# A change to a kernel

A Trainium2 kernel in raw Bass. Each change is traced through the code before it is run; then its result is given, and at the end why.

## The inputs

From the reference program:

~~~python
D_MODEL = 1024
BATCH = 1
SEQ = 512
DEPTH = 2
N_A_LAYERS = DEPTH // 2
N_B_LAYERS = DEPTH - N_A_LAYERS
S5_GROUP = 16
S5_GROUPS = D_MODEL // S5_GROUP
S5_STATE = 64
DT_MIN = 1e-3
DT_MAX = 1e-1
LAMBDA_RE_MAX = -1e-4
HEAD_DIM = 64
N_Q_HEADS = D_MODEL // HEAD_DIM
N_KV_HEADS = 4
Q_PER_KV = N_Q_HEADS // N_KV_HEADS
WINDOW = 128
BLOCK = 128
D_FF = 4 * D_MODEL
NORM_EPS = 1e-5
kernel_name = "yoco_s5_swa_sink_hybrid"
_drawn_inputs = setup_inputs
def setup_inputs(seed: int = 0) -> dict:
    key = jax.random.key(seed)
    ks = jax.random.split(key, 26)
    f32 = jnp.float32
    nrm = lambda k, shape, s: jax.random.normal(k, shape, f32) * s
    G, P, GC, D = S5_GROUPS, S5_STATE, S5_GROUP, D_MODEL
    HQ = N_Q_HEADS * HEAD_DIM
    HKV = N_KV_HEADS * HEAD_DIM
    x = jax.random.normal(ks[0], (BATCH, SEQ, D), f32)
    norm_mix = 1.0 + nrm(ks[1], (DEPTH, D), 0.02)
    norm_mlp = 1.0 + nrm(ks[2], (DEPTH, D), 0.02)
    norm_kv = 1.0 + nrm(ks[3], (D,), 0.02)
    norm_final = 1.0 + nrm(ks[4], (D,), 0.02)
    s5_a_re = -0.5 + nrm(ks[5], (N_A_LAYERS, G, P), 0.01)
    s5_a_im = (jnp.pi * jnp.arange(P, dtype=f32))[None, None, :] + nrm(ks[6], (N_A_LAYERS, G, P), 0.01)
    s5_log_dt = jax.random.uniform(ks[7], (N_A_LAYERS, G), f32, math.log(DT_MIN), math.log(DT_MAX))
    s5_b_re = nrm(ks[8], (N_A_LAYERS, G, P, GC), (2.0 * GC) ** -0.5)
    s5_b_im = nrm(ks[9], (N_A_LAYERS, G, P, GC), (2.0 * GC) ** -0.5)
    s5_c_re = nrm(ks[10], (N_A_LAYERS, G, GC, P), P ** -0.5)
    s5_c_im = nrm(ks[11], (N_A_LAYERS, G, GC, P), P ** -0.5)
    s5_d = nrm(ks[12], (N_A_LAYERS, D), 1.0)
    s5_w_glu = nrm(ks[13], (N_A_LAYERS, D, 2 * D), D ** -0.5)
    s5_b_glu = nrm(ks[14], (N_A_LAYERS, 2 * D), 0.01)
    w_kv = nrm(ks[15], (D, 2 * HKV), D ** -0.5)
    b_kv = nrm(ks[16], (2 * HKV,), 0.01)
    w_q = nrm(ks[17], (N_B_LAYERS, D, HQ), D ** -0.5)
    b_q = nrm(ks[18], (N_B_LAYERS, HQ), 0.01)
    sinks = nrm(ks[19], (N_B_LAYERS, N_Q_HEADS), 0.5)
    w_o = nrm(ks[20], (N_B_LAYERS, HQ, D), HQ ** -0.5)
    b_o = nrm(ks[21], (N_B_LAYERS, D), 0.01)
    w_mlp_in = nrm(ks[22], (DEPTH, D, D_FF), D ** -0.5)
    w_mlp_out = nrm(ks[23], (DEPTH, D_FF, D), D_FF ** -0.5)
    return {"x": x, "norm_mix": norm_mix, "norm_mlp": norm_mlp, "norm_kv": norm_kv,
            "norm_final": norm_final, "s5_a_re": s5_a_re, "s5_a_im": s5_a_im,
            "s5_log_dt": s5_log_dt, "s5_b_re": s5_b_re, "s5_b_im": s5_b_im,
            "s5_c_re": s5_c_re, "s5_c_im": s5_c_im, "s5_d": s5_d, "s5_w_glu": s5_w_glu,
            "s5_b_glu": s5_b_glu, "w_kv": w_kv, "b_kv": b_kv, "w_q": w_q, "b_q": b_q,
            "sinks": sinks, "w_o": w_o, "b_o": b_o, "w_mlp_in": w_mlp_in,
            "w_mlp_out": w_mlp_out}
def setup_inputs(seed=0):
    import zlib
    import numpy as np
    out = dict(_drawn_inputs(seed))
    spreads = {}
    factors = {'norm_mix': 6.371,
     'norm_kv': 8.0,
     'norm_final': 8.074,
     's5_a_re': 64.0,
     's5_b_glu': 8.0,
     'b_kv': 46.775,
     'b_q': 8.0,
     'sinks': 64.0,
     'b_o': 46.278}
    for name, (base, spread) in spreads.items():
        noise = np.random.default_rng([zlib.crc32(name.encode()), seed]).standard_normal(out[name].shape)
        drawn = base * np.exp(spread * noise) if base else spread * noise
        out[name] = __import__('jax').numpy.asarray(drawn.astype(out[name].dtype))
    for name, factor in factors.items():
        out[name] = (out[name] * factor).astype(out[name].dtype)
    return out
~~~

## The kernel

This version passes the check below. Parts that the changes do not touch are left out, as marked.

~~~python
from contextlib import ExitStack
import numpy as np
import concourse.bass as bass
from concourse import mybir
F32 = mybir.dt.float32
F32R = mybir.dt.float32r
ALU = mybir.AluOpType
ACT = mybir.ActivationFunctionType
AX = mybir.AxisListType
P = 128
D = 1024
L = 512
KT = D // P
FF = 4 * D
NB_FF = FF // D
EPS = 1e-5
J = 8
NK = L // J
C = 16
G = D // C
S = 64
GP = G // 2
OCT = 8
NO = G // OCT
OGP = OCT // 2
HD = 64
NQ = 16
NKV = 4
BLK = 128
NBLK = L // BLK
QUADS = 4
LAM_MAX = -1e-4
U_GLU = 0
U_MLP = (U_GLU + 2 * KT, U_GLU + 2 * KT + 2 * NB_FF * KT + 4 + 2 * KT)
U_KV = U_MLP[0] + 2 * NB_FF * KT
U_Q = U_KV + 4
U_O = U_Q + KT
NU = U_MLP[1] + 2 * NB_FF * KT
assert U_O + KT == U_MLP[1] and U_GLU == 0
PRM = {}
_at = 0
# ... lines 42 to 45 left out
N_PRM = _at
N_LAM = PRM["log_dt"][1]
NPOW = (J + 1) + J
CST = {}
# ... lines 50 to 53 left out
N_CST = _at
COL = {}
# ... lines 56 to 60 left out
N_COL = _at
H_MLP = (KT, KT + NB_FF * KT + KT)
H_O = KT + NB_FF * KT
SETUP_EXP, SETUP_PH, SETUP_POW, SETUP_MS = 4, 10, 25, 46
STAT_A = (1, 3, 4, 5)
TWO_PI = 6.283185
PI_ = 3.1415925
ROUND = 1.5 * 2.0 ** 23
def build(nc, panels, xu_d, x_d, prm_d, ddiag_d, cst_d, mask_d, col_d, out_d):
    ctx = ExitStack()
    with ctx:
        def sb(name, shape, dt=F32, where=ctx):
            return where.enter_context(nc.sbuf_tensor(name, shape, dt))
        def sem(name):
            return ctx.enter_context(nc.semaphore(name))
# ... lines 76 to 88 left out
        stat = sb("stat", [P, L])
        scol = sb("scol", [P, NBLK])
        gate_sb = sb("gate_sb", [P, 2])
        t1 = sb("t1", [P, L])
        t2 = sb("t2", [P, 2, L])
        s5 = ExitStack()
        prm = sb("prm", [P, N_PRM], where=s5)
        ddiag = sb("ddiag", [C, 2, GP, C], where=s5)
        small = sb("small", [P, 16, GP], where=s5)
        ph = sb("ph", [P, GP, NPOW], where=s5)
        mag = sb("mag", [P, GP, NPOW], where=s5)
        rnd = sb("rnd", [P, GP, NPOW], where=s5)
        l_im = sb("l_im", [P, GP, NPOW], where=s5)
        l_re = sb("l_re", [P, GP, NPOW], where=s5)
        nl_re = sb("nl_re", [P, GP, J + 1], where=s5)
        nl_im = sb("nl_im", [P, GP, J + 1], where=s5)
        x_re = sb("x_re", [P, GP, J], where=s5)
        x_im = sb("x_im", [P, GP, J], where=s5)
        cosk = sb("cosk", [P, GP, NK], where=s5)
        sink_ = sb("sink_", [P, GP, NK], where=s5)
        phk = t1.rearrange("p (g k) -> p g k", k=NK)
        phr = rstd.rearrange("p (g k) -> p g k", k=NK)
        rstd_u = sb("rstd_u", [P, 2, NK], where=s5)
        p_ri = sb("p_ri", [P, 2, 2, OGP, J, C], where=s5)
        u_sb = sb("u_sb", [P, 2, OCT, NK], where=s5)
        w_k = sb("w_k", [P, 2, OGP, J + 1, C], where=s5)
        w_ri = sb("w_ri", [P, 2, 2, OGP, J + 1, C], where=s5)
        v_ri = sb("v_ri", [P, 2, 2, OGP, P], where=s5)
        k_out = sb("k_out", [C, 2, OGP, P], where=s5)
        p_0 = sb("p_0", [P, 2, OGP, 2, 32], where=s5)
        toep = sb("toep", [P, 2, 2, OGP, P], where=s5)
        decay = sb("decay", [P, 2, 2, OGP, NK], where=s5)
        rc = sb("rc", [P, 2, OGP, NK], where=s5)
        rs = sb("rs", [P, 2, OGP, NK], where=s5)
        rb = sb("rb", [P, 2, OGP, NK], where=s5)
        st = sb("st", [P, 2, 2, OGP, NK + 1], where=s5)
        y_sb = sb("y_sb", [P, 2, OCT * NK], where=s5)
        xy = sb("xy", [P, G, NK], where=s5)
        s5.close()
        hid = sb("hid", [P, 2, 2, KT, L], F32R)
        over = ExitStack()
        act = sb("act", [P, 2, KT, L], F32R, where=over)
        over.close()
        over = ExitStack()
        qT = sb("qT", [P, KT, L], where=over)
        qstage = sb("qstage", [P, 2, 4, BLK], where=over)
        pT = sb("pT", [P, 2, 4, 2, BLK], where=over)
        o_sb = sb("o_sb", [P, 2, 4, HD], where=over)
        fill = sb("fill", [P, 32 * 256 - (KT * L + 2 * 4 * BLK + 2 * 4 * 2 * BLK + 2 * 4 * HD)], where=over)
        kT = sb("kT", [P, 2, BLK + L], where=over)
        v_sb = sb("v_sb", [P, 1 + NBLK, NKV * HD], where=over)
        s_sb = sb("s_sb", [P, 2, 4, 2 * BLK], where=over)
        mask = sb("mask", [P, NBLK, 2 * BLK], where=over)
        mx = sb("mx", [P, 2, 4], where=over)
        negm = sb("negm", [P, 2, 4], where=over)
        sm = sb("sm", [P, 2, 4], where=over)
        es = sb("es", [P, 2, 4], where=over)
        den = sb("den", [P, 2, 4], where=over)
        rden = sb("rden", [P, 2, 4], where=over)
        over.close()
        ps = ctx.enter_context(nc.psum_tensor("ps", [P, 8, 512], F32))
        s_lam, s_prm, s_cst, s_h, s_col, s_mask, s_dd = (sem(n) for n in (
            "lam_in", "prm_in", "cst_in", "h_in", "col_in", "mask_in", "ddiag_in"))
        s_xu = [sem(f"xu_in{c}") for c in range(4)]
        raw_in = [sem("raw_in0"), sem("raw_in1")]
        w_hi_done, w_split = sem("w_hi_done"), sem("w_split")
        unit_done, bank_free = sem("unit_done"), sem("bank_free")
        setup_v, setup_a = sem("setup_v"), sem("setup_a")
        frame_v, frame_a = sem("frame_v"), sem("frame_a")
        sq_ready, sq_used = sem("sq_ready"), sem("sq_used")
        zeroed, passed = sem("zeroed"), sem("passed")
        p_step, p_done, p_copied, w_copied = sem("p_step"), sem("p_done"), sem("p_copied"), sem("w_copied")
        u_step, u_done, u_copied = sem("u_step"), sem("u_done"), sem("u_copied")
        w_step, w_done = sem("w_step"), sem("w_done")
        t_mm, k_mm, b_mm, y_mm = sem("t_mm"), sem("k_mm"), sem("b_mm"), sem("y_mm")
        v_evac, k_evac, k_diag = sem("v_evac"), sem("k_evac"), sem("k_diag")
        b_read, rot, st_done = sem("b_read"), sem("rot"), sem("st_done")
        t_in = [sem("toep_in0"), sem("toep_in1")]
        gelu_done = sem("gelu_done")
        y_evac, y_turned = sem("y_evac"), sem("y_turned")
        y_hi, y_lo = sem("y_hi"), sem("y_lo")
        sig_done, glu_val = sem("sig_done"), sem("glu_val")
        h_added, sq_tmp, sq_acc = sem("h_added"), sem("sq_tmp"), sem("sq_acc")
        n_hi, n_lo = sem("n_hi"), sem("n_lo")
        stat_mm, stat_v, stat_a = sem("stat_mm"), sem("stat_v"), sem("stat_a")
        stat_col_mm, stat_c = sem("stat_col_mm"), sem("stat_c")
        hid_t, hid_sq, hid_hi, hid_lo = sem("hid_t"), sem("hid_sq"), sem("hid_hi"), sem("hid_lo")
        kv_tmp, kv_done, pads = sem("kv_tmp"), sem("kv_done"), sem("pads")
        q_tmp, q_done = sem("q_tmp"), sem("q_done")
        q_staged, s_mm, s_masked, m_step = sem("q_staged"), sem("s_mm"), sem("s_masked"), sem("m_step")
        p_exp, es_done, den_done, rden_done = sem("p_exp"), sem("es_done"), sem("den_done"), sem("rden_done")
        pt_mm, pt_v, pt_a = sem("pt_mm"), sem("pt_v"), sem("pt_a")
        o_mm, o_norm, ot_mm, ot_hi, ot_lo = sem("o_mm"), sem("o_norm"), sem("ot_mm"), sem("ot_hi"), sem("ot_lo")
        out_t, out_s = sem("out_tile"), sem("out_stored")
        def wait(eng, s, value):
            if not (isinstance(value, int) and value <= 0):
                eng.wait_ge(s, value)
        def C_(name):
            a, b = CST[name]
            return cst[:, a:b]
        def COLS(name):
            a, b = COL[name]
            return col[:, a:b]
        def PR(name):
            a, b = PRM[name]
            return prm[:, a:b]
        def octets(eng, stages, late=None):
            def step(o, par, c):
                for stage, lag in stages:
                    if lag in ("begin", "end"):
                        if c.get(lag) is not None:
                            stage(c[lag])
                    elif not isinstance(o, int) or 0 <= o - lag < NO:
                        stage(o - lag, (par - lag) % 2)
            for o in range(-2, 2):
                step(o, o, {"begin": 1, "end": 1} if o == 1 else {})
            with eng.Fori(1, NO // 2 - 1) as i:
                step(2 * i, 0, {"begin": i + 1})
                step(2 * i + 1, 1, {"end": i + 1})
            for o in range(NO - 2, NO + 2):
                if o == NO and late:
                    late()
                step(o, o, {})
        def swapped_first(ahead, here):
            def ahead_(o, q):
                if not (isinstance(o, int) and o in (1, 2)):
                    ahead(o, q)
            def here_(o, q):
                here(o, q)
                if isinstance(o, int) and o in (0, 1):
                    ahead(o + 1, 1 - q)
            return [(ahead_, -1), (here_, 0)]
        ident, ones = C_("ident"), C_("ones")
        block = ctx.enter_context(nc.Block())
        @block.sync
        def _(sp):
            sp.dma_start(prm[:, 0:N_LAM], prm_d[:, 0:N_LAM]).then_inc(s_lam, 16)
            sp.dma_start(cst[:], cst_d).then_inc(s_cst, 16)
            for c in range(4):
                part = slice(2 * c * OCT, (2 * c + 2) * OCT)
                sp.dma_start(xy[:, part, :], xu_d[:, part, :]).then_inc(s_xu[c], 16)
            sp.dma_start(prm[:, N_LAM:], prm_d[:, N_LAM:]).then_inc(s_prm, 16)
            sp.dma_start(ddiag[:], ddiag_d).then_inc(s_dd, 16)
            sp.dma_start(col[:], col_d).then_inc(s_col, 16)
            for s in range(2):
                sp.dma_start(raw[:, s, :], panels[s]).then_inc(raw_in[s], 16)
            sp.dma_start(h[:], x_d).then_inc(s_h, 16)
            def toeplitz(o, q):
                wait(sp, k_diag, o + 1)
                wait(sp, zeroed, 3)
                for j in range(J):
                    sp.dma_start(toep[j * C:(j + 1) * C, q, :, :, j * C:].rearrange("p e g n -> p (e g) n"),
                                 k_out[:, :, :, 0:(J - j) * C].rearrange("p e g n -> p (e g) n")
                                 ).then_inc(t_in[q], 16)
            def next_panels():
                for u in (2, 3):
                    wait(sp, w_split, u - 1)
                    sp.dma_start(raw[:, u % 2, :], panels[u]).then_inc(raw_in[u % 2], 16)
            octets(sp, [(toeplitz, 0)], late=next_panels)
            wait(sp, y_lo, KT)
            sp.dma_start(mask[:], mask_d).then_inc(s_mask, 16)
            with sp.Fori(2, NU // 2) as i:
                for s in range(2):
                    sp.wait_ge(w_split, 2 * i + s - 1)
                    sp.sem_inc(passed, 1)
                    sp.dma_start(raw[:, s, :], panels[2 * i + s]).then_inc(raw_in[s], 16)
            for m in range(KT):
                wait(sp, out_t, m + 1)
                sp.dma_start(out_d[m], h[:, m, :]).then_inc(out_s, 16)
            sp.wait_ge(out_s, 16 * KT)
        @block.gpsimd
        def _(pool):
            def gate():
                nc.gpsimd.tensor_tensor(gate_sb[:, 0:1], gate_sb[:, 1:2], gate_sb[:, 1:2], ALU.mult)
            nc.gpsimd.memset(gate_sb[:], 0.0).then_inc(zeroed, 1)
            wait(pool, zeroed, 1)
            nc.gpsimd.memset(st[:], 0.0).then_inc(zeroed, 1)
            nc.gpsimd.memset(toep[:], 0.0).then_inc(zeroed, 1)
            nc.gpsimd.memset(p_0[:], 0.0).then_inc(zeroed, 1)
            def readout(o, q):
                c_re = prm[:, bass.ds(PRM["c_re"][0] + o * OGP * C, OGP * C)].rearrange(
                    "p (g c) -> p g c", c=C).unsqueeze(2).to_broadcast([P, OGP, J + 1, C])
                c_im = prm[:, bass.ds(PRM["c_im"][0] + o * OGP * C, OGP * C)].rearrange(
                    "p (g c) -> p g c", c=C).unsqueeze(2).to_broadcast([P, OGP, J + 1, C])
                def lam(table):
                    return table[:, bass.ds(o * OGP, OGP), 0:J + 1].unsqueeze(3).to_broadcast([P, OGP, J + 1, C])
                wait(pool, w_done, 2 * o)
                gate()
                for i, (c, table) in enumerate(((c_re, l_re), (c_im, nl_im), (c_re, nl_im), (c_im, nl_re))):
                    nc.gpsimd.tensor_tensor(w_tmp[:, i], c, lam(table), ALU.mult).then_inc(w_step, 1)
                pool.wait_ge(w_step, 4 * o + 4)
                wait(pool, k_mm, o)
                wait(pool, w_copied, o)
                wait(pool, st_done, 2 * o - 2)
                gate()
                nc.gpsimd.tensor_tensor(w_k[:], w_tmp[:, 0:3:2], w_tmp[:, 1:4:2], ALU.add).then_inc(w_done, 1)
                r8 = mag[:, bass.ds(o * OGP, OGP), J:J + 1].to_broadcast([P, OGP, NK])
                for ri in range(2):
                    ins = nc.gpsimd.tensor_tensor(decay[:, q, ri], r8,
                                                  C_("keep").unsqueeze(1).to_broadcast([P, OGP, NK]), ALU.mult)
                ins.then_inc(w_done, 1)
            wait(pool, s_cst, 16)
            wait(pool, s_prm, 16)
            wait(pool, setup_v, SETUP_POW)
            wait(pool, setup_a, 3)
            readout(0, 0)
            wait(pool, sq_ready, NO)
            for o in range(NO):
                part = xy[:, o * OCT:(o + 1) * OCT, :]
                nc.gpsimd.tensor_tensor(part, part, PR("g_in")[:, o * OCT:(o + 1) * OCT].unsqueeze(2).to_broadcast(
                    [P, OCT, NK]), ALU.mult).then_inc(u_step, 1)
            readout(1, 1)
            with pool.Fori(1, NO // 2) as i:
                readout(2 * i, 0)
                readout(2 * i + 1, 1)
            wait(pool, w_done, 2 * NO)
            wait(pool, p_done, 2 * NO)
            def split(u, s):
                pool.wait_ge(raw_in[s % 2], 16 * (u // 2 + 1) if isinstance(u, int) else 8 * (u - s) + 16 * (s // 2 + 1))
                wait(pool, unit_done, u - 3)
                gate()
                nc.gpsimd.tensor_scalar(w_hi[:, s, :], raw[:, s % 2, :], 1.0, 0.0, ALU.mult, ALU.add
                                        ).then_inc(w_hi_done, 1)
                pool.wait_ge(w_hi_done, u + 1)
                nc.gpsimd.tensor_tensor(w_lo[:, s, :], raw[:, s % 2, :], w_hi[:, s, :].bitcast(F32),
                                        ALU.subtract).then_inc(w_split, 1)
            for s in range(4):
                split(s, s)
            with pool.Fori(1, NU // 4) as i:
                for s in range(4):
                    split(4 * i + s, s)
        @block.scalar
        def _(a):
            act_fn = nc.scalar.activation
            wait(a, s_lam, 16)
            act_fn(small[:, 0], PR("log_dt"), ACT.Exp).then_inc(setup_a, 1)
            wait(a, setup_v, SETUP_EXP)
            act_fn(small[:, 4], small[:, 3], ACT.Tanh, scale=0.5).then_inc(setup_a, 1)
# ... lines 327 to 329 left out
            act_fn(l_re[:], ph[:], ACT.Sin, scale=PI_).then_inc(setup_a, 1)
            for o in range(NO):
                wait(a, s_xu[o // 2], 16)
                wait(a, sq_used, o - 1)
# ... lines 334 to 337 left out
            def frame(c):
                wait(a, frame_v, 5 * c + 3)
                pairs = bass.ds(8 * c, 8)
                act_fn(sink_[:, pairs], phk[:], ACT.Sin, scale=TWO_PI).then_inc(frame_a, 1)
                act_fn(cosk[:, pairs], phk[:], ACT.Sin, scale=PI_).then_inc(frame_a, 1)
            def copy_u(o, q):
                wait(a, u_done, o + 1)
                wait(a, y_mm, o - 1)
                act_fn(u_sb[:, q].rearrange("p g k -> p (g k)"),
                       xy[:, bass.ds(o * OCT, OCT), :].rearrange("p g k -> p (g k)"), ACT.Copy).then_inc(u_copied, 1)
                if isinstance(o, int) and o == 0:
                    frame(0)
            def copy_w(o, q):
                wait(a, w_done, 2 * o + 1)
                wait(a, y_mm, o - 1)
                act_fn(w_ri[:, q].rearrange("p r g j c -> p (r g j c)"),
                       w_k[:].rearrange("p r g j c -> p (r g j c)"), ACT.Copy).then_inc(w_copied, 1)
            def evacuate_v(o, q):
                wait(a, t_mm, o + 1)
                act_fn(v_ri[:, q].rearrange("p r g n -> p r (g n)"), ps[:, 0:2, :], ACT.Copy).then_inc(v_evac, 1)
            def evacuate_k(o, q):
                wait(a, k_mm, o + 1)
                wait(a, t_in[1 - q], 16 * J * ((o + 1) // 2))
                for e in range(2):
                    act_fn(k_out[:, e].rearrange("p g n -> p (g n)"), ps[32 * e:32 * e + C, 2, :],
                           ACT.Copy).then_inc(k_evac, 1)
            def copy_p(o, q):
                wait(a, p_done, 2 * o + 2)
                wait(a, zeroed, 4)
                wait(a, k_mm, o)
                for e in range(2):
                    r = slice(64 * e, 64 * e + 64)
                    act_fn(p_0[r, :, :, e, 0:C], p_ri[r, q, :, :, J - 1, :], ACT.Copy).then_inc(p_copied, 1)
            y_rows = y_sb[0:NK].rearrange("p a n -> p (a n)")
            def evacuate_y(o, q):
                wait(a, y_mm, o + 1)
                wait(a, y_turned, o)
                for e in range(2):
                    act_fn(y_rows.rearrange("p (j g e c) -> p e g j c", j=J, g=OGP, e=2)[:, e],
                           ps[0:NK, 5 + e, :].rearrange("p (g j c) -> p g j c", j=J, c=C), ACT.Copy).then_inc(y_evac, 1)
            def gelu(o, q):
                wait(a, y_turned, o + 1)
                act_fn(xy[:, bass.ds(o * OCT, OCT), :].rearrange("p g k -> p (g k)"), ps[:, 7, :],
                       ACT.Gelu_apprx_tanh).then_inc(gelu_done, 1)
            ahead, here = swapped_first(evacuate_v, evacuate_k)
            octets(a, [(copy_p, 0), (copy_u, 0), (evacuate_y, 2), ahead, (copy_w, 0), here, (frame, "begin"), (gelu, 2)])
            for o in range(NO):
                wait(a, gelu_done, o + 1)
                act_fn(hid[:, 0, 0, o, :], xy[:, o * OCT:(o + 1) * OCT, :].rearrange("p g k -> p (g k)"),
                       ACT.Copy).then_inc(y_hi, 1)
            def norm_hi(added, m, outs):
                wait(a, h_added, added)
                for g, dst in outs:
                    act_fn(dst[:, 0, bass.ds(m, 1), :].rearrange("p a n -> p (a n)"),
                           h[:, bass.ds(m, 1), :].rearrange("p a n -> p (a n)"),
                           ACT.Copy, scale=col[:, bass.ds(COL[g][0] + m, 1)]).then_inc(n_hi, 1)
            def root(n):
                wait(a, stat_v, 2 * n + 2)
                act_fn(rstd[:], stat[:], ACT.Sqrt).then_inc(stat_a, 1)
# ... lines 397 to 404 left out
            def mlp(layer):
                n0 = H_MLP[layer]
                root(0 if layer == 0 else 2)
                def hidden(b, par):
                    for m in range(KT):
                        n = NB_FF * KT * layer + KT * b + m
                        a.wait_ge(hid_sq, n + 1)
                        act_fn(hid[:, par, 0, m, :], t2[:, m % 2, :], ACT.Copy).then_inc(hid_hi, 1)
# ... lines 413 to 422 left out
            def stage(Q):
                u, n, q = Q // NBLK, Q % NBLK, Q % 2
                wait(a, q_done, 2 * u + 2)
                wait(a, pads, 1)
                wait(a, s_mm, Q - 1)
                for e in range(2):
                    r = slice(64 * e, 64 * e + 64)
                    act_fn(qstage[r, q, e:e + 3:2, :], qT[r, 2 * u:2 * u + 2, bass.ds(n * BLK, BLK)],
                           ACT.Copy, scale=HD ** -0.5).then_inc(q_staged, 1)
            def exps(Q):
                u, n, q = Q // NBLK, Q % NBLK, Q % 2
                a.wait_ge(m_step, 4 * Q + 4)
                act_fn(es[:, q, :], sm[:, q, :], ACT.Exp).then_inc(es_done, 1)
                for i in range(4):
                    act_fn(s_sb[:, q, i, :], s_sb[:, q, i, :], ACT.Exp, bias=negm[:, q, i:i + 1],
                           accum_out=den[:, q, i:i + 1]).then_inc(p_exp, 1)
            def turned(Q):
                u, n, q = Q // NBLK, Q % NBLK, Q % 2
                a.wait_ge(pt_mm, Q + 1)
                act_fn(pT[:, q, 0:2].rearrange("p i b n -> p (i b n)"), ps[:, 4, :], ACT.Copy).then_inc(pt_a, 1)
            def o_hi(Q):
                u, n, q = Q // NBLK, Q % NBLK, Q % 2
                a.wait_ge(ot_mm, Q + 1)
                act_fn(hid[:, 1, 0, 2 * u:2 * u + 2, bass.ds(n * BLK, BLK)],
                       ps[:, 7, q * 256:q * 256 + 256].rearrange("p (t n) -> p t n", t=2),
                       ACT.Copy).then_inc(ot_hi, 1)
            stage(0)
            skewed([(turned, 2), (stage, -1), (o_hi, 3), (exps, 0)])
            with a.Fori(0, KT) as m:
                norm_hi(H_O + 1 + m, m, [("g_mlp1", act)])
            mlp(1)
            root(3)
        @block.vector
        def _(v):
            tt, ts, stt = nc.vector.tensor_tensor, nc.vector.tensor_scalar, nc.vector.scalar_tensor_tensor
            count = [0]
            def link(ins):
                count[0] += 1
                ins.then_inc(setup_v, 1)
                v.wait_ge(setup_v, count[0])
            def sm_(i):
                return small[:, i]
            def turns(dst, tmp):
                link(ts(tmp, dst, ROUND, ROUND, ALU.add, ALU.subtract))
                link(tt(dst, dst, tmp, ALU.subtract))
            nc.vector.memset(acc[:], 0.0).then_inc(sq_acc, 1)
            nc.vector.memset(stat[:], 0.0).then_inc(bank_free, 4)
            wait(v, s_lam, 16)
            wait(v, s_cst, 16)
            re, im = sm_(1), PR("a_im")
            link(ts(re, PR("a_re"), LAM_MAX, None, ALU.min))
            wait(v, setup_a, 1)
            link(tt(sm_(2), im, sm_(0), ALU.mult))
            link(tt(sm_(3), re, sm_(0), ALU.mult))
            power = C_("pow").unsqueeze(1).to_broadcast([P, GP, NPOW])
            link(tt(mag[:], sm_(3).unsqueeze(2).to_broadcast([P, GP, NPOW]), power, ALU.mult))
            assert count[0] == SETUP_EXP
            link(ts(sm_(2), sm_(2), 1.0 / (2.0 * np.pi), None, ALU.mult))
            turns(sm_(2), sm_(5))
            link(tt(ph[:], sm_(2).unsqueeze(2).to_broadcast([P, GP, NPOW]), power, ALU.mult))
            turns(ph[:], rnd[:])
            assert count[0] == SETUP_PH
            link(ts(sm_(6), sm_(2), float(J), None, ALU.mult))
            turns(sm_(6), sm_(5))
            wait(v, setup_a, 5)
            link(ts(sm_(7), sm_(4), -1.0, 1.0, ALU.mult, ALU.add))
            link(nc.vector.reciprocal(sm_(7), sm_(7)))
            link(stt(sm_(7), sm_(4), 2.0, sm_(7), ALU.mult, ALU.mult))
            sh1 = l_re[:, :, 1:2].rearrange("p g a -> p (g a)")
            link(stt(sm_(8), sh1, -2.0, sh1, ALU.mult, ALU.mult))
            link(stt(sm_(9), sm_(8), 1.0, sm_(7), ALU.add, ALU.mult))
            link(tt(sm_(9), sm_(9), sm_(8), ALU.add))
            link(tt(l_re[:], l_re[:], l_re[:], ALU.mult))
            link(ts(l_re[:], l_re[:], -2.0, 1.0, ALU.mult, ALU.add))
            link(tt(l_re[:], l_re[:], mag[:], ALU.mult))
            link(tt(l_im[:], l_im[:], mag[:], ALU.mult))
            link(ts(nl_re[:], l_re[:, :, 0:J + 1], -1.0, None, ALU.mult))
            link(ts(nl_im[:], l_im[:, :, 0:J + 1], -1.0, None, ALU.mult))
            assert count[0] == SETUP_POW
            li1 = l_im[:, :, 1:2].rearrange("p g a -> p (g a)")
            link(tt(sm_(5), re, re, ALU.mult))
            link(tt(sm_(10), im, im, ALU.mult))
            link(tt(sm_(5), sm_(5), sm_(10), ALU.add))
            link(nc.vector.reciprocal(sm_(5), sm_(5)))
            link(tt(sm_(10), sm_(9), re, ALU.mult))
            link(tt(sm_(11), li1, im, ALU.mult))
            link(tt(sm_(10), sm_(10), sm_(11), ALU.add))
            link(tt(sm_(10), sm_(10), sm_(5), ALU.mult))
            link(tt(sm_(12), li1, re, ALU.mult))
            link(tt(sm_(13), sm_(9), im, ALU.mult))
            link(tt(sm_(12), sm_(12), sm_(13), ALU.subtract))
            link(tt(sm_(12), sm_(12), sm_(5), ALU.mult))
            f_re = sm_(10).unsqueeze(2).to_broadcast([P, GP, J])
            f_im = sm_(12).unsqueeze(2).to_broadcast([P, GP, J])
            lr, li = l_re[:, :, J + 1:], l_im[:, :, J + 1:]
            tmp = rnd[:, :, 0:J]
            link(tt(x_re[:], lr, f_re, ALU.mult))
            link(tt(tmp, li, f_im, ALU.mult))
            link(tt(x_re[:], x_re[:], tmp, ALU.subtract))
            link(tt(x_im[:], lr, f_im, ALU.mult))
            link(tt(tmp, li, f_re, ALU.mult))
            link(tt(x_im[:], x_im[:], tmp, ALU.add))
            wait(v, sq_used, NO)
            link(nc.vector.tensor_reduce(rstd_u[:, 0], ps[:, 7, :].rearrange("p (g k) -> p k g", k=NK), AX.X, ALU.add))
            link(ts(rstd_u[:, 0], rstd_u[:, 0], 1.0 / D, EPS, ALU.mult, ALU.add))
            link(nc.vector.reciprocal(rstd_u[:, 1], rstd_u[:, 0]))
            assert count[0] == SETUP_MS
            wait(v, setup_a, 6)
            wait(v, s_dd, 16)
            wait(v, s_prm, 16)
            def frame(c):
                pairs = bass.ds(8 * c, 8)
                wait(v, frame_a, 2 * c)
                tt(phk[:], small[:, 6, pairs].unsqueeze(2).to_broadcast([P, 8, NK]),
                   C_("chunk").unsqueeze(1).to_broadcast([P, 8, NK]), ALU.mult).then_inc(frame_v, 1)
                v.wait_ge(frame_v, 5 * c + 1)
                ts(phr[:], phk[:], ROUND, ROUND, ALU.add, ALU.subtract).then_inc(frame_v, 1)
                v.wait_ge(frame_v, 5 * c + 2)
                tt(phk[:], phk[:], phr[:], ALU.subtract).then_inc(frame_v, 1)
            def frame_end(c):
                pairs = bass.ds(8 * c, 8)
                v.wait_ge(frame_a, 2 * c + 2)
                tt(cosk[:, pairs], cosk[:, pairs], cosk[:, pairs], ALU.mult).then_inc(frame_v, 1)
                v.wait_ge(frame_v, 5 * c + 4)
                ts(cosk[:, pairs], cosk[:, pairs], -2.0, 1.0, ALU.mult, ALU.add).then_inc(frame_v, 1)
            def project(o, q):
                def b(name):
                    return prm[:, bass.ds(PRM[name][0] + o * OGP * C, OGP * C)].rearrange(
                        "p (g c) -> p g c", c=C).unsqueeze(2).to_broadcast([P, OGP, J, C])
                def x(table):
                    return table[:, bass.ds(o * OGP, OGP), :].unsqueeze(3).to_broadcast([P, OGP, J, C])
                wait(v, p_done, 2 * o)
                for i, (bb, xx) in enumerate((("b_re", x_re), ("b_im", x_im), ("b_re", x_im), ("b_im", x_re))):
                    tt(p_tmp[:, i], b(bb), x(xx), ALU.mult).then_inc(p_step, 1)
            def first_frame(o, q):
                if isinstance(o, int) and o == 0:
                    frame(0)
            def project_sum(o, q):
                v.wait_ge(p_step, 4 * o + 4)
                wait(v, t_mm, o - 1)
                wait(v, p_copied, 2 * o - 2)
                tt(p_ri[:, q, 0], p_tmp[:, 0], p_tmp[:, 1], ALU.subtract).then_inc(p_done, 1)
                tt(p_ri[:, q, 1], p_tmp[:, 2], p_tmp[:, 3], ALU.add).then_inc(p_done, 1)
            def inputs(o, q):
                wait(v, u_step, o + 1)
                part = xy[:, bass.ds(o * OCT, OCT), :]
                tt(part, part, rstd_u[:, 0].unsqueeze(1).to_broadcast([P, OCT, NK]), ALU.mult).then_inc(u_done, 1)
            def skip_connection(o):
                wait(v, k_evac, 2 * o + 2)
                tt(k_out[:, :, :, 0:C], k_out[:, :, :, 0:C],
                   ddiag[:, :, bass.ds(o * OGP, OGP), :], ALU.add).then_inc(k_diag, 1)
            def run_states(o, q):
                first = isinstance(o, int) and o == 0
                if first:
                    frame_end(0)
                    skip_connection(o)
                cos = cosk[:, bass.ds(o * OGP, OGP), :].rearrange("p g k -> p (g k)").unsqueeze(1).to_broadcast([P, 2, OGP * NK])
                sin = sink_[:, bass.ds(o * OGP, OGP), :].rearrange("p g k -> p (g k)").unsqueeze(1).to_broadcast([P, 2, OGP * NK])
                def flat(t):
                    return t.rearrange("p r g k -> p r (g k)")
                b = ps[:, 4, :].rearrange("p (r n) -> p r n", r=2)
                if isinstance(o, int) and o % 2 == 0:
                    v.wait_ge(frame_v, 5 * (o // 2) + 5)
                wait(v, st_done, 2 * o)
                wait(v, b_mm, o + 1)
                tt(flat(rc[:]), b, cos, ALU.mult).then_inc(rot, 1)
                tt(flat(rs[:]), b, sin, ALU.mult).then_inc(b_read, 1)
                v.wait_ge(rot, 6 * o + 1)
                v.wait_ge(b_read, o + 1)
                tt(rb[:, 0], rc[:, 0], rs[:, 1], ALU.add).then_inc(rot, 1)
                tt(rb[:, 1], rc[:, 1], rs[:, 0], ALU.subtract).then_inc(rot, 1)
                v.wait_ge(rot, 6 * o + 3)
                v.wait_ge(w_done, 2 * o + 2)
                nc.vector.tensor_tensor_scan(rb[:].rearrange("p r g k -> p (r g k)"),
                                             decay[:, q].rearrange("p r g k -> p (r g k)"),
                                             rb[:].rearrange("p r g k -> p (r g k)"),
                                             0.0, ALU.mult, ALU.add).then_inc(rot, 1)
                v.wait_ge(rot, 6 * o + 4)
                tt(flat(rc[:]), flat(rb[:]), cos, ALU.mult).then_inc(rot, 1)
                tt(flat(rs[:]), flat(rb[:]), sin, ALU.mult).then_inc(rot, 1)
                v.wait_ge(rot, 6 * o + 6)
                wait(v, zeroed, 3)
                wait(v, y_mm, o - 1)
                tt(st[:, q, 0, :, 1:], rc[:, 0], rs[:, 1], ALU.subtract).then_inc(st_done, 1)
                tt(st[:, q, 1, :, 1:], rs[:, 0], rc[:, 1], ALU.add).then_inc(st_done, 1)
                if not first:
                    skip_connection(o)
            octets(v, [(project_sum, -1), (inputs, -1), (first_frame, 0), (frame, "begin"), (project, -2),
                       (run_states, 0),
                       (frame_end, "end")])
            for o in range(NO):
                wait(v, y_hi, o + 1)
                tt(hid[:, 0, 1, o, :], xy[:, o * OCT:(o + 1) * OCT, :].rearrange("p g k -> p (g k)"),
                   hid[:, 0, 0, o, :].bitcast(F32), ALU.subtract).then_inc(y_lo, 1)
            def tile(t, m):
                return t[:, bass.ds(m, 1), :].rearrange("p a n -> p (a n)")
            def normed(added, norm, n_base, m, outs):
                v.wait_ge(h_added, added)
                tt(t1[:], tile(h, m), tile(h, m), ALU.mult).then_inc(sq_tmp, 1)
                v.wait_ge(sq_tmp, norm * KT + m + 1)
                v.wait_ge(sq_acc, norm * (KT + 1) + m + 1)
                tt(acc[:], acc[:], t1[:], ALU.add).then_inc(sq_acc, 1)
                for i, (g, dst) in enumerate(outs):
                    v.wait_ge(n_hi, n_base + i + 1)
                    stt(tile(dst[:, 1], m), tile(h, m), col[:, bass.ds(COL[g][0] + m, 1)],
                        tile(dst[:, 0], m).bitcast(F32), ALU.mult, ALU.subtract).then_inc(n_lo, 1)
            def inverse(n, cols=False):
                wait(v, stat_mm, n + 1)
                if cols:
                    wait(v, stat_col_mm, 1)
                ts(stat[:], ps[:, 7, :], 1.0 / D, EPS, ALU.mult, ALU.add).then_inc(stat_v, 1)
                if cols:
                    ts(scol[:], ps[:, 6, 0:NBLK], 1.0 / D, EPS, ALU.mult, ALU.add).then_inc(stat_c, 1)
                wait(v, stat_v, 2 * n + 1)
                nc.vector.reciprocal(stat[:], stat[:]).then_inc(stat_v, 1)
                nc.vector.memset(acc[:], 0.0).then_inc(sq_acc, 1)
                if cols:
                    v.wait_ge(stat_c, 1)
                    nc.vector.reciprocal(scol[:], scol[:]).then_inc(stat_c, 1)
            wait(v, s_h, 16)
            wait(v, s_col, 16)
            with v.Fori(0, KT // 2) as i:
                for e in range(2):
                    m = 2 * i + e
                    v.wait_ge(sig_done, m + 1)
                    v.wait_ge(sq_acc, m + 1)
                    stt(t1[:], ps[:, 2 * e, :], col[:, bass.ds(COL["b_val"][0] + m, 1)], t2[:, e, :],
                        ALU.add, ALU.mult).then_inc(bank_free, 2)
                    v.wait_ge(bank_free, 4 + 2 * m + 2)
                    hv = tile(h, m).rearrange("p (k j) -> p j k", j=J)
                    tt(hv, t1[:].rearrange("p (j k) -> p j k", j=J), hv, ALU.add).then_inc(h_added, 1)
                    normed(m + 1, 0, m, m, [("g_mlp0", act)])
            def mlp(layer):
                base, n0, norm = U_MLP[layer], H_MLP[layer], 2 * layer
                inverse(norm)
                wait(v, stat_a, STAT_A[norm])
                def hidden(b, par):
                    for m in range(KT):
                        U = base + m + (0 if isinstance(b, int) and b == 0 else 2 * KT * b - KT)
                        n = NB_FF * KT * layer + KT * b + m
                        v.wait_ge(unit_done, U + 1)
                        stt(t1[:], ps[:, m % 4, :], 0.0, rstd[:], ALU.max, ALU.mult).then_inc(bank_free, 1)
                        v.wait_ge(bank_free, 4 + U + 1)
                        tt(t2[:, m % 2, :], t1[:], t1[:], ALU.mult).then_inc(hid_sq, 1)
                        v.wait_ge(hid_hi, n + 1)
                        tt(hid[:, par, 1, m, :], t2[:, m % 2, :], hid[:, par, 0, m, :].bitcast(F32),
                           ALU.subtract).then_inc(hid_lo, 1)
                def output(b, last):
                    U0 = base + 2 * KT * b + (KT if last else 2 * KT)
                    a0 = n0 + KT * b
                    with v.Fori(0, KT // 4) as i:
                        for s in range(4):
                            m = 4 * i + s
                            v.wait_ge(unit_done, U0 + 1 + m)
                            v.wait_ge(h_added, a0 + m)
                            tt(tile(h, m), ps[:, s, :], tile(h, m), ALU.add).then_inc(bank_free, 1)
                            v.wait_ge(bank_free, 4 + U0 + 1 + m)
                            v.sem_inc(h_added, 1)
                            if last and layer == 0:
                                normed(a0 + m + 1, 1, KT + 2 * m, m, [("g_kv", act), ("g_q", hid[:, 0])])
                            elif last:
                                normed(a0 + m + 1, 3, 4 * KT, m, [])
                hidden(0, 0)
                with v.Fori(0, NB_FF // 2 - 1) as i:
                    hidden(2 * i + 1, 1)
                    output(2 * i, False)
                    hidden(2 * i + 2, 0)
                    output(2 * i + 1, False)
                hidden(NB_FF - 1, 1)
                output(NB_FF - 2, False)
                output(NB_FF - 1, True)
            mlp(0)
            inverse(1, cols=True)
            wait(v, stat_a, STAT_A[1])
            nc.vector.memset(kT[:, :, 0:BLK], 0.0).then_inc(pads, 1)
            nc.vector.memset(v_sb[:, 0, :], 0.0).then_inc(pads, 1)
            for t in range(2):
                wait(v, unit_done, U_KV + t + 1)
                wait(v, kv_done, t)
                tt(t1[:], ps[:, t, :], rstd[:], ALU.mult).then_inc(bank_free, 1)
                wait(v, bank_free, 4 + U_KV + t + 1)
                ts(kT[:, t, BLK:], t1[:], COLS("b_k")[:, t:t + 1], None, ALU.add).then_inc(kv_done, 1)
            wait(v, unit_done, U_KV + 4)
            for n in range(NBLK):
                stt(v_sb[:, 1 + n, :], ps[:, 2 + n // 2, (n % 2) * 2 * P:(n % 2 + 1) * 2 * P], rcol[:, n:n + 1],
                    COLS("b_v"), ALU.mult, ALU.add).then_inc(kv_done, 1)
            v.wait_ge(kv_done, 2 + NBLK)
            v.sem_inc(bank_free, 2)
            wait(v, kv_done, 2 + NBLK)
            nc.vector.memset(qstage[:], 0.0).then_inc(pads, 1)
            def queries(m):
                v.wait_ge(unit_done, U_Q + 1 + m)
                tt(t1[:], ps[:, 2 + m % 2, :], rstd[:], ALU.mult).then_inc(bank_free, 1)
                v.wait_ge(bank_free, 4 + U_Q + 1 + m)
                ts(qT[:, m, :], t1[:], COLS("b_q")[:, m:m + 1], None, ALU.add).then_inc(q_done, 1)
                v.wait_ge(q_done, m + 1)
            queries(0)
            queries(1)
            wait(v, s_mask, 16)
            def maxima(Q):
                u, n, q = Q // NBLK, Q % NBLK, Q % 2
                sink = COLS("sink")[:, 4 * u:4 * u + 4]
                v.wait_ge(s_mm, Q + 1)
                tt(s_sb[:, q], ps[:, 0:2, :].rearrange("p a (i n) -> p (a i) n", n=2 * BLK),
                   mask[:, bass.ds(n, 1), :].to_broadcast([P, 4, 2 * BLK]), ALU.add).then_inc(s_masked, 1)
# ... lines 728 to 734 left out
            def denominators(Q):
                u, n, q = Q // NBLK, Q % NBLK, Q % 2
                v.wait_ge(p_exp, 4 * Q + 4)
                tt(den[:, q], den[:, q], es[:, q], ALU.add).then_inc(den_done, 1)
                v.wait_ge(den_done, Q + 1)
                nc.vector.reciprocal(rden[:, q], den[:, q]).then_inc(rden_done, 1)
            def turned(Q):
                u, n, q = Q // NBLK, Q % NBLK, Q % 2
                v.wait_ge(pt_mm, Q + 1)
                ts(pT[:, q, 2:4].rearrange("p i b n -> p (i b n)"), ps[:, 5, :], 1.0, None, ALU.mult).then_inc(pt_v, 1)
            def normalize(Q):
                u, n, q = Q // NBLK, Q % NBLK, Q % 2
                v.wait_ge(o_mm, Q + 1)
                v.wait_ge(rden_done, Q + 1)
                tt(o_sb[:, q], ps[:, 6, q * 256:q * 256 + 256].rearrange("p (i d) -> p i d", d=HD),
                   rden[:, q].unsqueeze(2).to_broadcast([P, 4, HD]), ALU.mult).then_inc(o_norm, 1)
            def o_low(Q):
                u, n, q = Q // NBLK, Q % NBLK, Q % 2
                v.wait_ge(ot_hi, Q + 1)
                tt(hid[:, 1, 1, 2 * u:2 * u + 2, bass.ds(n * BLK, BLK)],
                   ps[:, 7, q * 256:q * 256 + 256].rearrange("p (t n) -> p t n", t=2),
                   hid[:, 1, 0, 2 * u:2 * u + 2, bass.ds(n * BLK, BLK)].bitcast(F32),
                   ALU.subtract).then_inc(ot_lo, 1)
            def next_queries(Q):
                if Q % 2 == 0 and 2 + Q // 2 < KT:
                    queries(2 + Q // 2)
            skewed([(turned, 2), (maxima, 0), (normalize, 2), (denominators, 1), (o_low, 3), (next_queries, 0)])
# ... lines 762 to 776 left out
        def _(pe):
            mm, turn = nc.tensor.matmul, nc.tensor.transpose
            wait(pe, s_cst, 16)
            for o in range(NO):
                wait(pe, sq_ready, o + 1)
                mm(ps[:, 7, :], C_("same_step"), y_sb[:, o % 2, :], start=(o == 0), stop=(o == NO - 1)
                   ).then_inc(sq_used, 1)
            def fold(o, q):
                wait(pe, p_done, 2 * o + 2)
                wait(pe, v_evac, o)
                for ri in range(2):
                    for g in range(OGP):
                        last = turn(ps[:, ri, g * P:(g + 1) * P], p_ri[:, q, ri, g].rearrange("p j c -> p (j c)"), ident)
                last.then_inc(t_mm, 1)
            def sums(o, q):
                wait(pe, v_evac, o + 1)
                wait(pe, u_copied, o + 1)
                wait(pe, b_read, o)
                for g in range(OGP):
                    for e in range(2):
                        for ri in range(2):
                            last = mm(ps[64 * e:64 * e + 64, 4, (ri * OGP + g) * NK:(ri * OGP + g + 1) * NK],
                                      v_ri[:, q, ri, g, 64 * e:64 * e + 64], u_sb[:, q, 2 * g + e, :],
                                      start=True, stop=True)
                last.then_inc(b_mm, 1)
            def lags(o, q):
                wait(pe, w_done, 2 * o + 1)
                wait(pe, p_copied, 2 * o + 2)
                wait(pe, k_evac, 2 * o)
                pe.sem_inc(passed, 1)
                for g in range(OGP):
                    for ri in range(2):
                        last = mm(ps[0:64, 2, g * P:(g + 1) * P], p_0[:, ri, g].rearrange("p e c -> p (e c)"),
                                  w_k[:, ri, g, 0:J, :].rearrange("p j c -> p (j c)"), start=(ri == 0), stop=(ri == 1))
                last.then_inc(k_mm, 1)
# ... lines 812 to 827 left out
            def turn_y(o, q):
                wait(pe, y_evac, 2 * o + 2)
                wait(pe, gelu_done, o)
                pe.sem_inc(passed, 1)
                for j in range(J):
                    last = turn(ps[:, 7, j * NK:(j + 1) * NK],
                                y_sb[0:NK].rearrange("p a n -> p (a n)")[:, j * P:(j + 1) * P], ident[0:NK, 0:NK])
                last.then_inc(y_turned, 1)
            def later_sums(o, q):
                if not (isinstance(o, int) and o == 0):
                    sums(o, q)
            def lags_then_sums(o, q):
                lags(o, q)
                if isinstance(o, int) and o == 0:
                    sums(o, q)
            ahead, here = swapped_first(fold, lags_then_sums)
            octets(pe, [ahead, (later_sums, 0), here, (turn_y, 2), (outputs, 1)])
            def unit(U, s, x, ready=None, tiles=range(KT), bank=None, free=None):
                bank = s if bank is None else bank
                if tiles[0] == 0:
                    pe.wait_ge(w_split, U + 1)
# ... lines 849 to 870 left out
            def units(n, U0, x, ready=None):
                with pe.Fori(0, n // 4) as i:
                    for s in range(4):
                        unit(U0 + 4 * i + s, s, x, ready)
            def stats(norm):
                wait(pe, sq_acc, (norm + 1) * (KT + 1))
                mm(ps[:, 7, :], ones, acc[:], start=True, stop=True).then_inc(stat_mm, 1)
            def mlp(layer):
                base = U_MLP[layer]
                n_lo0 = 0 if layer == 0 else 3 * KT
                paired(base, 0, act, (n_lo, n_lo0 + 1))
                stats(2 * layer)
                paired(base + 2, 2, act, (n_lo, n_lo0 + 1))
                units(4, base + 4, act)
                def second(b, U0, par):
                    pe.wait_ge(hid_lo, NB_FF * KT * layer + KT * b + KT)
                    units(KT, U0, hid[:, par])
# ... lines 888 to 917 left out
            def query_unit(m, tiles):
                unit(U_Q + m, m % 4, hid[:, 0], (n_lo, KT + 2, 2), tiles, bank=2 + m % 2,
                     free=(bank_free, U_Q + m + 3))
            def out_unit(m, tiles):
                free = ((bank_free, U_O + m + 3), (bank_free, U_O + m + 3), (s_masked, QUADS * NBLK),
                        (s_masked, QUADS * NBLK))[m]
                wait(pe, ot_lo, NBLK * (tiles[-1] // 2 + 1))
                unit(U_O + m, m, hid[:, 1], None, tiles, bank=(m + 2) % 4, free=free)
# ... lines 926 to 929 left out
            def scores(Q):
                u, n, q = Q // NBLK, Q % NBLK, Q % 2
                wait(pe, q_staged, 2 * Q + 2)
                wait(pe, s_masked, Q)
                wait(pe, kv_done, 2 + NBLK)
                wait(pe, pads, 3)
                wait(pe, bank_free, 4 + U_Q)
                for i in range(4):
                    last = mm(ps[:, i // 2, (i % 2) * 2 * BLK:(i % 2 + 1) * 2 * BLK], qstage[:, q, i, :],
                              kT[:, u // 2, bass.ds(n * BLK, 2 * BLK)], start=True, stop=True)
                last.then_inc(s_mm, 1)
            def turn_p(Q):
                u, n, q = Q // NBLK, Q % NBLK, Q % 2
                pe.wait_ge(p_exp, 4 * Q + 4)
                wait(pe, pt_a, Q)
                wait(pe, pt_v, Q)
                for i in range(4):
                    for b in range(2):
                        at = (i % 2) * 2 * BLK + b * BLK
                        last = turn(ps[:, 4 + i // 2, at:at + BLK], s_sb[:, q, i, b * BLK:(b + 1) * BLK], ident)
                last.then_inc(pt_mm, 1)
# ... lines 951 to 962 left out
            def turn_o(Q):
                u, n, q = Q // NBLK, Q % NBLK, Q % 2
                pe.wait_ge(o_norm, Q + 1)
                wait(pe, ot_lo, Q)
                for t in range(2):
                    last = turn(ps[:, 7, q * 256 + t * P:q * 256 + (t + 1) * P],
                                o_sb[:, q, 2 * t:2 * t + 2, :].rearrange("p e d -> p (e d)"), ident)
                last.then_inc(ot_mm, 1)
            early, middle = range(0, 4), range(4, 6)
            beside = {Q: [(query_unit, 2 + (Q + 1) // 2, first_half if Q % 2 else second_half)]
                      for Q in range(2 * (KT - 2) - 1)}
            last_quad = QUADS * NBLK - 1
# ... lines 975 to 979 left out
            def dense(Q):
                for work, m, tiles in beside.get(Q, []):
                    work(m, tiles)
# ... lines 983 to 990 left out
def skewed(stages):
    last = QUADS * NBLK
    longest = max(lag for _, lag in stages if lag is not None)
    for Q in range(last + longest):
        for stage, lag in stages:
            if lag is None:
                stage(Q)
            elif 0 <= Q - lag < last:
                stage(Q - lag)
def _feature_rows(a):
    return a.T.reshape(KT, P, L).transpose(1, 0, 2)
def _panels(w):
    n = w.shape[1] // P
    return w.reshape(KT, P, n, P).transpose(2, 1, 0, 3).reshape(n, P, KT * P)
def kernel(**inputs):
# ... lines 1006 to 1009 left out
    def states(a):
        a = a.reshape((GP, 2, S) + a.shape[2:])
        return np.moveaxis(a, 0, 2).reshape((P, GP) + a.shape[3:])
    def cols(a):
        return a.reshape(-1, P).T
    def rows(a):
        return np.broadcast_to(a, (P, a.size))
# ... lines 1017 to 1022 left out
    def mlp(layer):
        w_in = _panels(f["w_mlp_in"][layer])
        w_out = [_panels(f["w_mlp_out"][layer][b * D:(b + 1) * D]) for b in range(NB_FF)]
        order = [w_in[0:KT]]
        for b in range(1, NB_FF):
            order += [w_in[b * KT:(b + 1) * KT], w_out[b - 1]]
        order.append(w_out[NB_FF - 1])
        return [p for block in order for p in block]
# ... lines 1031 to 1053 left out
    keep[0] = 0
    step = np.arange(P) // C
    cst = np.concatenate([
        rows(np.concatenate([np.arange(J + 1), np.arange(J)[::-1]])), rows(np.arange(NK)), rows(keep),
        step[:, None] == step[None, :], np.eye(P), np.ones((P, P))], axis=1).astype(np.float32)
    back = np.arange(BLK)[:, None] + BLK - np.arange(2 * BLK)[None, :]
    inside = (back >= 0) & (back < BLK)
# ... lines 1061 to 1069 left out
    aps = [nc.dram_tensor(k, v.shape, F32, kind="ExternalInput").ap() for k, v in arrays.items()]
    out = nc.dram_tensor("out", (KT, P, L), F32, kind="ExternalOutput").ap()
# ... lines 1072 to 1075 left out
~~~

## The check

Each version is built for the chip and then run in the instruction-level simulator with its race detector on. The run must end, and the outputs must be finite and agree with the reference within bounds. A version can fail by a data race, a semaphore race, a deadlock, NaN or inf, wrong values, a read of memory that it has not written, or a refusal by the build. The simulator fills memory that was never written with NaN and refuses most reads of bytes that still belong to an earlier tile. The race detector takes semaphore waits and drains, with what follows from them, as order. Queue order serves between TensorE's matmuls and transposes, except in the row-tile case below; on another engine it does not order a compute instruction's write after an earlier compute instruction's read, whatever the distance. It also counts as data races, when nothing orders them, two engines on one PSUM bank and 32-partition quadrant, reads included; two matmuls from different row tiles of one tiling mode into one bank and quadrant; and two Pool instructions in which different Q7 cores both read or both write the same 16 partitions, the cores being counted from each operand's start partition. A wait on an engine's compute instruction covers its earlier compute instructions. Most reads of SBUF or PSUM bytes last written under another tensor's name are refused, padding included.

## Change 1, to the kernel above

~~~diff
--- before.py
+++ after.py
@@ -201,14 +201,14 @@
                     elif not isinstance(o, int) or 0 <= o - lag < NO:
                         stage(o - lag, (par - lag) % 2)
             for o in range(-2, 2):
-                step(o, o, {"begin": 1, "end": 1} if o == 1 else {})
+                step(o, o, {"begin": 1} if o == 1 else {})
             with eng.Fori(1, NO // 2 - 1) as i:
-                step(2 * i, 0, {"begin": i + 1})
-                step(2 * i + 1, 1, {"end": i + 1})
+                step(2 * i, 0, {"end": i})
+                step(2 * i + 1, 1, {"begin": i + 1})
             for o in range(NO - 2, NO + 2):
                 if o == NO and late:
                     late()
-                step(o, o, {})
+                step(o, o, {"end": o // 2} if o == NO - 2 else {})
         def swapped_first(ahead, here):
             def ahead_(o, q):
                 if not (isinstance(o, int) and o in (1, 2)):
@@ -608,8 +608,7 @@
                 if not first:
                     skip_connection(o)
             octets(v, [(project_sum, -1), (inputs, -1), (first_frame, 0), (frame, "begin"), (project, -2),
-                       (run_states, 0),
-                       (frame_end, "end")])
+                       (frame_end, "end"), (run_states, 0)])
             for o in range(NO):
                 wait(v, y_hi, o + 1)
                 tt(hid[:, 0, 1, o, :], xy[:, o * OCT:(o + 1) * OCT, :].rearrange("p g k -> p (g k)"),
~~~

### Trace

1. The hunks, in order.
 - Peeled steps -2..1 of `octets`: step 1 keeps `"begin": 1` and loses `"end": 1`.
 - Loop: step 2i now passes `"end": i`, and step 2i+1 passes `"begin": i + 1`.
 - Tail: step NO-2 passes `"end": o // 2`.
 - Vector stage list: `(frame_end, "end")` moves from after `run_states` to just before it. Touched are `phk` (t1), `phr` (rstd), `cosk`, `sink_`, `frame_v` and `frame_a`. PSUM banks and shapes stay as they are.

2. Which frames run? G = 64, so NO = 8, and the `Fori` has i = 1, 2. Before: begin 1, 2, 3 at steps 1, 2, 4, and end 1, 2, 3 at steps 1, 3, 5. After: begin 1, 2, 3 at steps 1, 3, 5, and end 1, 2, 3 at steps 2, 4, 6. Frame 0 still starts through `first_frame` and ends inside `run_states(0)`. Each frame has one begin and one end. Frame c covers pairs 8c..8c+7, that is octets 2c and 2c+1, so end c at step 2c precedes its first user in program order.

3. Do the counts still match? The order on vector is frame(1), end(1), frame(2), end(2), frame(3), end(3), unchanged. frame(1) takes `frame_v` from 5 to 8, end(1) to 10, frame(2) to 13, end(2) to 15. `frame(c)` waits `frame_a` 2c, and `frame_end(c)` waits 2c+2. Scalar's `frame(c)` waits 5c+3, which is 8, 13, 18. All are reachable. The other engines, sync and PE, have no stage with "begin" or "end".

4. Can the later placement deadlock? Vector step 2 waits `frame_a` 4, given by scalar's frame(1) at the end of its step 1. Before it, scalar needs evacuate_k(1) (`k_mm` 2, and toeplitz(0) through `k_diag` 1) and evacuate_v(2) (`t_mm` 3, through `project_sum(2)` in vector step 1). All of these come from vector work before the wait. At step 4, `frame_a` 6 needs scalar step 3: evacuate_k(3) wants toeplitz(2), which rests on `skip_connection(2)` in vector step 2, and evacuate_v(4) wants project_sum(4) from vector step 3. At step 6, `frame_a` 8 has the same form. No cycle appears among the printed lines; those of `outputs` are partly left out.

5. Is `phk` reused safely? frame(2) at step 3 waits `frame_a` 4, so scalar's two reads for frame 1 are over. `sink_` pairs 8..15 are written by scalar's first activation of the frame, and `frame_end(1)` has waited for `frame_a` 4 before octet 2. Both are ordered.

6. Is `cosk` complete before `run_states(2)` reads it? In step 2 the new order is project_sum(3), inputs(3), project(4), frame_end(1), run_states(2). `frame_end(1)` ends with `ts(cosk[:, pairs], cosk[:, pairs], -2.0, 1.0, ...).then_inc(frame_v, 1)`, which gives `frame_v` 10 on pairs 8..15. Nothing in `frame_end` waits for 10. The guard in `run_states` is `if isinstance(o, int) and o % 2 == 0: v.wait_ge(frame_v, 5 * (o // 2) + 5)`. In the loop o is `2 * i`, built from the `Fori` value and not a Python int, so no wait is emitted for octets 2 and 4.

7. Could another wait cover it? The next waits are `wait(v, st_done, 2 * o)`, 4, from run_states(1), and `wait(v, b_mm, o + 1)`, 3. sums(2) on PE hangs on `v_evac` 3, `u_copied` 3 and `b_read` 2, and their vector sources (project_sum(2), inputs(2), run_states(1)) all precede the `ts`. Then `tt(flat(rc[:]), b, cos, ALU.mult)` reads `cosk` pairs 8..11. The Trainium skill's VectorE page says that the DRAIN does not make a same-engine read-after-write safe. The write and the read are therefore unordered.

8. What ordered them before? end(1) was in step 1, and frame(2) in step 2 executed `v.wait_ge(frame_v, 5 * c + 1)`, 11, ahead of run_states(2). That wait on a later vector instruction covered the `ts`. It now falls in step 3, after the read.

9. Other octets: run_states(3) comes after frame(2)'s wait for 11. Octet 4 repeats the fault, with `frame_v` 15 unwaited. Octet 6 is peeled, o is an int, and the wait for 20 is emitted. Octet 0 waits for 5.

10. Weighing: schedule and counts close, but at octets 2 and 4 the last write of `cosk` is followed at once by a read with no semaphore between them. No other fault was found that would be met sooner. The forecast is a data race on `cosk`, at the first loop trip.

Verdict before the run: it fails with a data race (chance of passing: 4 in 100).

### Result

The version failed with a data race.

~~~text
RaceCondition: Single-core race (core 0)
READ(cosk) without proper synchronization with prior op WRITE(cosk) which is DVE instruction #110, but this READ is only synchronized with DVE instructions through #109.
Prior Instruction I-1515 : DVE TensorScalarPtr wait:S[frame_v]>=R[DVE_tmp_1512] out=[dt.float32@cosk_set:R[DVE_tmp_1508][[2048, 128], [1, 512]]] in=[dt.float32@cosk_set:R[DVE_tmp_1508][[2048, 128], [1, 512]], -2, 1] op0=AluOpType.mult reverse0=False op1=AluOpType.add reverse1=False apply_transpose=False is_tensor_scalar_addr=False is_scalar_tensor_tensor=False is_tensor_tensor_scan=False negate_second_output=False  update:S[frame_v]++1
Current Instruction I-1520 : DVE TensorTensor out=[dt.float32@rc_set:[[512, 128], [1, 512]]] in=[dt.float32@ps_set+2048:[[4096, 128], [1, 512]], dt.float32@cosk_set:R[DVE_tmp_1527][[2048, 128], [0, 2], [1, 256]]] op=AluOpType.mult  update:S[rot]++1
~~~

## Trying a fix

Step 6 found it, and step 9 its repeat: I-1515 is the last `ts` of `frame_end(1)`, I-1520 the `rc` multiply of `run_states(2)`. The loop skips the integer-only wait, so `frame_end` itself must wait for `frame_v` 5c+5; that serves octets 2 and 4 alike.

~~~diff
--- before.py
+++ after.py
@@ -546,4 +546,5 @@
                 v.wait_ge(frame_v, 5 * c + 4)
                 ts(cosk[:, pairs], cosk[:, pairs], -2.0, 1.0, ALU.mult, ALU.add).then_inc(frame_v, 1)
+                v.wait_ge(frame_v, 5 * c + 5)
             def project(o, q):
                 def b(name):
~~~

Each `frame_end(c)` now holds vector until its own fifth increment, at 5, 10, 15 and 20, before `run_states` reads `cosk`. The counts stay the same, and the wait needs only an instruction already issued on that engine, so it adds no cycle. It is redundant for the peeled octets 0 and 6. The remaining risk is a fault in the later steps that the first race hid, perhaps through the left-out lines; the moved frames look ordered by `frame_a`. Chance of passing: 93 in 100.

The patched version passed the check.

The run confirms that the added wait closes the race and that the moved schedule ends with correct values; it was not run on a chip. The message names instructions, not octets, so `run_states(2)` is inferred from the first loop trip; octet 4 was never tested unmended. This cures the fault and keeps the whole change. In octet 0 `skip_connection` now also waits for the last `ts`, which it does not need.

## Why change 1 failed

The check's rule decides: a VectorE read needs a semaphore wait, or an explicit drain, covering the earlier VectorE write, and the VectorE page backs it. Before the change, waits that ran between the two gave that cover for octets 2 and 4, among them the next frame's wait for 5c+1, and the wait of `project(o + 2)` for `p_done` 2 * (o + 2), which counts the `project_sum` queued after the `ts`. Harm on a chip is unclear: the page measures stale scalars and a stale tail of about 32 bf16 columns, while here 512 fp32 columns are written and the first 256 read (chip: not run).

The trace in hindsight. Steps 6 to 8 decided it and hold: the guard vanishes in the loop, `st_done` and `b_mm` give no cover, and `frame(2)`'s wait, which used to give it, now comes too late. Step 8 names only that one: `project(4)`'s wait for `p_done` 8, which also gave it, is still in step 2 but now comes before the `ts`. The result confirms the missing order on `cosk`; step 9's repeat at octet 4 was not shown separately. Step 4's freedom from deadlock rested partly on the left-out lines of `outputs`; the patched version, with the same schedule, ran to its end and supports it.

To carry over. When a producer stage is moved towards its consumer on VectorE, check that a semaphore wait covers its last write on the loop trips too, where a guard with `isinstance(o, int)` emits nothing, and look for the waits of the stages that used to run between the two.
